# Scan phase: the two block-diagonal score products per unit become one row-tiled product straight from the packed operand, with the buffers, stages and slot tables that go with it

A Trainium2 kernel in raw Bass, reviewed for correctness before it was run.

## The reference

~~~python
import jax, jax.numpy as jnp
from jax import lax
import numpy as np
D_MODEL = 2048
BATCH = 1
SEQ = 512
DEPTH = 1
HEAD_DIM = 64
ATTN_GROUPS = ((128, 1), (512, 4), (2048, 16))
N_ATTN_GROUPS = len(ATTN_GROUPS)
ATTN_HEADS_PER_GROUP = 8
ATTN_HEADS = N_ATTN_GROUPS * ATTN_HEADS_PER_GROUP
ATTN_WIDTH = ATTN_HEADS * HEAD_DIM
ATTN_OUT_WIDTH = ATTN_HEADS_PER_GROUP * HEAD_DIM
ALIBI_MAX_BIAS = 8.0
RWKV_HEADS = 16
RWKV_WIDTH = RWKV_HEADS * HEAD_DIM
DECAY_LORA = 64
ICLR_LORA = 64
GATE_LORA = 160
N_DIRS = 2
N_BRANCHES = 2
RWKV_IN_WIDTH = 3 * RWKV_WIDTH + DECAY_LORA + ICLR_LORA + GATE_LORA
IN_WIDTH = 3 * ATTN_WIDTH + RWKV_IN_WIDTH + N_BRANCHES * D_MODEL
FFN_HIDDEN = -(-8 * D_MODEL // (3 * 256)) * 256
RMS_EPS = 1e-6
GN_EPS = 64e-5
L2_EPS = 1e-12
NEG_INF = -1e30
kernel_name = 'hybrid_dilated_attn_rwkv7_swiglu'
def rms_norm(t, w, eps=RMS_EPS):
    tf = t.astype(jnp.float32)
    return tf * lax.rsqrt(jnp.mean(tf * tf, axis=-1, keepdims=True) + eps) * w.astype(jnp.float32)
def dilated_band_attention(q, k, v, dilation, half, slopes):
    b, s, h, e = q.shape
    n = s // dilation
    nb = -(-n // half)
    n_pad = nb * half
    def to_residue(t):
        return t.reshape(b, n, dilation, h, e).transpose(0, 2, 3, 1, 4)
    def band(t):
        tp = jnp.pad(t, ((0, 0), (0, 0), (0, 0), (half, n_pad - n + half), (0, 0)))
        tp = tp.reshape(b, dilation, h, nb + 2, half, e)
        return jnp.concatenate([tp[:, :, :, :-2], tp[:, :, :, 1:-1], tp[:, :, :, 2:]], axis=-2)
    qb = jnp.pad(to_residue(q), ((0, 0), (0, 0), (0, 0), (0, n_pad - n), (0, 0)))
    qb = qb.reshape(b, dilation, h, nb, half, e)
    kb = band(to_residue(k))
    vb = band(to_residue(v))
    q_idx = jnp.arange(nb)[:, None] * half + jnp.arange(half)[None, :]
    k_idx = jnp.arange(nb)[:, None] * half - half + jnp.arange(3 * half)[None, :]
    rel = k_idx[:, None, :] - q_idx[:, :, None]
    valid = (jnp.abs(rel) <= half) & (k_idx[:, None, :] >= 0) & (k_idx[:, None, :] < n)
    dist = (jnp.abs(rel) * dilation).astype(jnp.float32)
    scores = jnp.einsum('bdhnqe,bdhnke->bdhnqk', qb, kb)
    scores = scores - slopes[None, None, :, None, None, None] * dist
    scores = jnp.where(valid, scores, NEG_INF)
    m = jnp.max(scores, axis=-1, keepdims=True)
    p = jnp.exp(scores - m)
    den = jnp.sum(p, axis=-1, keepdims=True)
    out = jnp.einsum('bdhnqk,bdhnke->bdhnqe', p, vb) / den
    lse = (m + jnp.log(den))[..., 0]
    out = out.reshape(b, dilation, h, n_pad, e)[:, :, :, :n].transpose(0, 3, 1, 2, 4).reshape(b, s, h, e)
    lse = lse.reshape(b, dilation, h, n_pad)[:, :, :, :n].transpose(0, 3, 1, 2).reshape(b, s, h)
    return out, lse
def token_shift_centred(z, mu_prev, mu_next):
    z_prev = jnp.pad(z, ((0, 0), (1, 0), (0, 0)))[:, :-1]
    z_next = jnp.pad(z, ((0, 0), (0, 1), (0, 0)))[:, 1:]
    return z + mu_prev * (z_prev - z) + mu_next * (z_next - z)
def dir_stack(fwd, bwd):
    return jnp.stack([fwd, jnp.flip(bwd, axis=1)])
def rwkv7_bidir_scan(r, w, k, v, kk, a):
    def step(state, inp):
        r_t, w_t, k_t, v_t, kk_t, a_t = inp
        sa = jnp.einsum('zbhvk,zbhk->zbhv', state, -kk_t)
        state = (state * w_t[..., None, :] + sa[..., :, None] * (kk_t * a_t)[..., None, :]
                 + v_t[..., :, None] * k_t[..., None, :])
        y = jnp.einsum('zbhvk,zbhk->zbhv', state, r_t)
        return state, y
    xs = tuple(jnp.moveaxis(t, 2, 0) for t in (r, w, k, v, kk, a))
    init = jnp.zeros(r.shape[:2] + (RWKV_HEADS, HEAD_DIM, HEAD_DIM), jnp.float32)
    _, y = lax.scan(step, init, xs)
    return jnp.moveaxis(y, 0, 2)
def to_heads(t):
    return t.reshape(t.shape[:-1] + (RWKV_HEADS, HEAD_DIM))
def setup_inputs(seed: int = 0) -> dict:
    key = jax.random.key(seed)
    ks = jax.random.split(key, 26)
    f32 = jnp.float32
    def nrm(k, shape, scale):
        return jax.random.normal(k, shape, f32) * scale
    L, C = DEPTH, RWKV_WIDTH
    ramp = jnp.linspace(-6.0, -1.0, C, dtype=f32)
    return {
        'x': nrm(ks[0], (BATCH, SEQ, D_MODEL), 1.0),
        'norm1_w': 1.0 + nrm(ks[1], (L, D_MODEL), 0.05),
        'w_in': nrm(ks[2], (L, D_MODEL, IN_WIDTH), D_MODEL ** -0.5),
        'b_gate': nrm(ks[3], (L, N_BRANCHES, D_MODEL), 0.1),
        'q_norm_w': 1.0 + nrm(ks[4], (L, HEAD_DIM), 0.05),
        'k_norm_w': 1.0 + nrm(ks[5], (L, HEAD_DIM), 0.05),
        'shift_mu_prev': jax.random.uniform(ks[6], (L, RWKV_IN_WIDTH), f32, 0.0, 0.5),
        'shift_mu_next': jax.random.uniform(ks[7], (L, RWKV_IN_WIDTH), f32, 0.0, 0.5),
        'decay_w0': ramp + nrm(ks[8], (L, N_DIRS, C), 0.1),
        'decay_w2': nrm(ks[9], (L, N_DIRS, DECAY_LORA, C), 0.5 * DECAY_LORA ** -0.5),
        'iclr_a0': nrm(ks[10], (L, N_DIRS, C), 0.1),
        'iclr_a2': nrm(ks[11], (L, N_DIRS, ICLR_LORA, C), 0.5 * ICLR_LORA ** -0.5),
        'gate_g2': nrm(ks[12], (L, GATE_LORA, C), GATE_LORA ** -0.5),
        'k_k': 0.85 + nrm(ks[13], (L, C), 0.05),
        'k_a': 1.0 + nrm(ks[14], (L, C), 0.05),
        'r_k': nrm(ks[15], (L, RWKV_HEADS, HEAD_DIM), 0.1),
        'ln_x_w': 1.0 + nrm(ks[16], (L, C), 0.05),
        'ln_x_b': nrm(ks[17], (L, C), 0.02),
        'w_branch_attn': nrm(ks[18], (L, ATTN_OUT_WIDTH, D_MODEL), ATTN_OUT_WIDTH ** -0.5),
        'w_branch_rwkv': nrm(ks[19], (L, C, D_MODEL), C ** -0.5),
        'w_out': nrm(ks[20], (L, D_MODEL, D_MODEL), D_MODEL ** -0.5),
        'norm2_w': 1.0 + nrm(ks[21], (L, D_MODEL), 0.05),
        'w_ffn_gate': nrm(ks[22], (L, D_MODEL, FFN_HIDDEN), D_MODEL ** -0.5),
        'w_ffn_up': nrm(ks[23], (L, D_MODEL, FFN_HIDDEN), D_MODEL ** -0.5),
        'w_ffn_down': nrm(ks[24], (L, FFN_HIDDEN, D_MODEL), FFN_HIDDEN ** -0.5),
    }
def reference(x, norm1_w, w_in, b_gate, q_norm_w, k_norm_w, shift_mu_prev, shift_mu_next,
              decay_w0, decay_w2, iclr_a0, iclr_a2, gate_g2, k_k, k_a, r_k, ln_x_w, ln_x_b,
              w_branch_attn, w_branch_rwkv, w_out, norm2_w, w_ffn_gate, w_ffn_up, w_ffn_down):
    f32 = jnp.float32
    b, s, _ = x.shape
    slopes = jnp.exp2(-ALIBI_MAX_BIAS * jnp.arange(1, ATTN_HEADS + 1, dtype=f32) / ATTN_HEADS)
    slopes = slopes.reshape(N_ATTN_GROUPS, ATTN_HEADS_PER_GROUP)
    cuts = np.cumsum([3 * ATTN_WIDTH, RWKV_IN_WIDTH]).tolist()
    rwkv_cuts = np.cumsum([RWKV_WIDTH, RWKV_WIDTH, RWKV_WIDTH, DECAY_LORA, ICLR_LORA]).tolist()
    for layer in range(DEPTH):
        h_in = rms_norm(x, norm1_w[layer]).astype(x.dtype)
        z = h_in @ w_in[layer]
        z_attn, z_rwkv, z_gate = jnp.split(z, cuts, axis=-1)
        qkv = z_attn.astype(f32).reshape(b, s, 3, N_ATTN_GROUPS, ATTN_HEADS_PER_GROUP, HEAD_DIM)
        q = rms_norm(qkv[:, :, 0], q_norm_w[layer]) * HEAD_DIM ** -0.5
        kq = rms_norm(qkv[:, :, 1], k_norm_w[layer])
        va = qkv[:, :, 2]
        outs, lses = [], []
        for g, (window, dilation) in enumerate(ATTN_GROUPS):
            o_g, lse_g = dilated_band_attention(q[:, :, g], kq[:, :, g], va[:, :, g],
                                                dilation, window // (2 * dilation), slopes[g])
            outs.append(o_g)
            lses.append(lse_g)
        alpha = jax.nn.softmax(jnp.stack(lses), axis=0)
        o_attn = jnp.sum(alpha[..., None] * jnp.stack(outs), axis=0).reshape(b, s, ATTN_OUT_WIDTH)
        zr = token_shift_centred(z_rwkv.astype(f32), shift_mu_prev[layer], shift_mu_next[layer])
        r, k_raw, v_raw, w_lo, a_lo, g_lo = jnp.split(zr, rwkv_cuts, axis=-1)
        w_log = -jax.nn.softplus(-(decay_w0[layer][:, None, None, :]
                                   + jnp.einsum('bsr,zrc->zbsc', jnp.tanh(w_lo), decay_w2[layer]))) - 0.5
        decay = jnp.exp(-jnp.exp(w_log))
        iclr = jax.nn.sigmoid(iclr_a0[layer][:, None, None, :]
                              + jnp.einsum('bsr,zrc->zbsc', a_lo, iclr_a2[layer]))
        gate = jax.nn.sigmoid(g_lo) @ gate_g2[layer]
        kk = to_heads(k_raw * k_k[layer])
        kk = kk / jnp.maximum(jnp.sqrt(jnp.sum(kk * kk, axis=-1, keepdims=True)), L2_EPS)
        k_dir = to_heads(k_raw[None] * (1.0 + (iclr - 1.0) * k_a[layer]))
        r_h, v_h = to_heads(r), to_heads(v_raw)
        decay_h, iclr_h = to_heads(decay), to_heads(iclr)
        wkv = rwkv7_bidir_scan(dir_stack(r_h, r_h), dir_stack(decay_h[0], decay_h[1]),
                               dir_stack(k_dir[0], k_dir[1]), dir_stack(v_h, v_h),
                               dir_stack(kk, kk), dir_stack(iclr_h[0], iclr_h[1]))
        wkv = wkv[0] + jnp.flip(wkv[1], axis=1)
        mu = jnp.mean(wkv, axis=-1, keepdims=True)
        var = jnp.mean(jnp.square(wkv - mu), axis=-1, keepdims=True)
        gn = ((wkv - mu) * lax.rsqrt(var + GN_EPS)).reshape(b, s, RWKV_WIDTH) * ln_x_w[layer] + ln_x_b[layer]
        bonus = jnp.sum(jnp.sum(r_h[None] * k_dir * r_k[layer], axis=-1, keepdims=True) * v_h[None], axis=0)
        o_rwkv = (gn + bonus.reshape(b, s, RWKV_WIDTH)) * gate
        gates = jax.nn.sigmoid(z_gate.astype(f32).reshape(b, s, N_BRANCHES, D_MODEL) + b_gate[layer])
        branch_a = o_attn.astype(x.dtype) @ w_branch_attn[layer]
        branch_b = o_rwkv.astype(x.dtype) @ w_branch_rwkv[layer]
        merged = gates[:, :, 0] * branch_a + gates[:, :, 1] * branch_b
        x = x + merged.astype(x.dtype) @ w_out[layer]
        h2 = rms_norm(x, norm2_w[layer]).astype(x.dtype)
        hid = jax.nn.silu(h2 @ w_ffn_gate[layer]) * (h2 @ w_ffn_up[layer])
        x = x + hid @ w_ffn_down[layer]
    return x
_drawn_inputs = setup_inputs
def setup_inputs(seed=0):
    import zlib
    import numpy as np
    out = dict(_drawn_inputs(seed))
    spreads = {}
    factors = {'b_gate': 4.112,
     'q_norm_w': 8.0,
     'k_norm_w': 8.0,
     'decay_w2': 4.689,
     'iclr_a0': 4.052,
     'k_k': 4.098,
     'k_a': 2.991,
     'ln_x_w': 3.573,
     'ln_x_b': 8.0}
    for name, (base, spread) in spreads.items():
        noise = np.random.default_rng([zlib.crc32(name.encode()), seed]).standard_normal(out[name].shape)
        drawn = base * np.exp(spread * noise) if base else spread * noise
        out[name] = __import__('jax').numpy.asarray(drawn.astype(out[name].dtype))
    for name, factor in factors.items():
        out[name] = (out[name] * factor).astype(out[name].dtype)
    return out
~~~

## The kernel before

This version passed the check below.

Parts that the change does not touch are left out, as marked.

~~~python
from contextlib import ExitStack
import numpy as np
import concourse.bass as bass
from concourse import mybir
F32 = mybir.dt.float32
F32R = mybir.dt.float32r
ALU = mybir.AluOpType
ACT = mybir.ActivationFunctionType
AX = mybir.AxisListType
P = 128
SEQ, D_MODEL = 512, 2048
TT = SEQ // P
KD = D_MODEL // P
HEAD_DIM = 64
ATTN_GROUPS = ((128, 1), (512, 4), (2048, 16))
ATTN_HPG = 8
ATTN_HEADS = 24
ATTN_WIDTH = ATTN_HEADS * HEAD_DIM
RW = 1024
NPAIR = RW // P
DECAY_LORA = ICLR_LORA = 64
GATE_LORA = 160
FFN = 5632
KF = FFN // P
RMS_EPS, GN_EPS, L2_EPS = 1e-6, 64e-5, 1e-12
COL_RKV = 3 * ATTN_WIDTH
COL_LORA = COL_RKV + 3 * RW
COL_G = COL_LORA + DECAY_LORA + ICLR_LORA
COL_GATES = COL_G + GATE_LORA
LORA_COLUMNS = (COL_LORA, COL_G, COL_G + P)
ROW_ATTN, ROW_RKV = 0, 3 * ATTN_WIDTH
ROW_SW = ROW_RKV + 3 * RW
ROW_IC = ROW_SW + 2 * RW
ROW_GATE = ROW_IC + 2 * RW
ROW_MIX = ROW_GATE + RW
ROW_KK = ROW_MIX + 2 * D_MODEL
ROW_BONUS = ROW_KK + RW
ROW_END = ROW_BONUS + RW
CH = 64
NCH = SEQ // CH
NQ = 4
HALF = 32
PARAMS = {}
# ... lines 44 to 50 left out
N_PARAM = _at
N_PARAM_A = PARAMS["w0"][0]
N_PARAM_B = PARAMS["c_self"][0] - N_PARAM_A
ROW_BYTES = 4 * P
class Shared:
    pass
def two_faced(nc, ctx, name, shape):
    with nc.sbuf_tensor(name + "_rounded", shape, F32R) as rounded:
        pass
    return rounded, ctx.enter_context(nc.sbuf_tensor(name + "_plain", shape, F32))
def weight_stream(nc, ctx, g, tag=""):
    g.w_raw = [ctx.enter_context(nc.sbuf_tensor(f"w_raw{s}{tag}", [P, KD, P], F32)) for s in range(2)]
    g.w_hi = [ctx.enter_context(nc.sbuf_tensor(f"w_hi{s}{tag}", [P, KD, P], F32R)) for s in range(2)]
    g.w_lo = [ctx.enter_context(nc.sbuf_tensor(f"w_lo{s}{tag}", [P, KD, P], F32R)) for s in range(2)]
    g.w_landed = [nc.alloc_semaphore(f"w_landed{s}{tag}") for s in range(2)]
    g.w_hi_ready = nc.alloc_semaphore(f"w_hi_ready{tag}")
    g.w_lo_ready = nc.alloc_semaphore(f"w_lo_ready{tag}")
    g.w_used = nc.alloc_semaphore(f"w_used{tag}")
    g.out_ready = nc.alloc_semaphore(f"out_ready{tag}")
    g.out_stored = [nc.alloc_semaphore(f"out_stored{s}{tag}") for s in range(2)]
# ... lines 71 to 87 left out
def split_hi(act, g, n, k, dmas=None):
    act.wait_ge(g.w_landed[n.slot], n.slot_count() if dmas is None else dmas)
    if n.c >= 2:
        act.wait_ge(g.w_used, n.count(2))
    act.copy(g.w_hi[n.slot][:, 0:k, :], g.w_raw[n.slot][:, 0:k, :]).then_inc(g.w_hi_ready, 1)
def split_lo(pool, g, n, k):
# ... lines 94 to 96 left out
    pool.tensor_tensor(g.w_lo[n.slot][:, 0:k, :], g.w_raw[n.slot][:, 0:k, :],
                       g.w_hi[n.slot][:, 0:k, :].bitcast(F32), ALU.subtract).then_inc(g.w_lo_ready, 1)
def products(pe, g, n, ks, bank, hi, lo, start=True, stop=True):
    ins = None
    for j, (kw, ka) in enumerate(ks):
# ... lines 102 to 128 left out
def attention_consts(pool, g, consts):
# ... lines 130 to 133 left out
    for j, (off, dil) in enumerate(((0, 1), (-64, 1), (-P, 1), (0, 4))):
        n = 2 * P if j < 3 else P
        pool.iota(g.dist[:, j, 0:n], base=off * dil, pattern=[[dil, n]], channel_multiplier=-dil,
                  allow_small_or_imprecise_dtypes=True).then_inc(consts, 1)
    pool.iota(g.dist[:, 4, 0:P], base=0, pattern=[[16, P]], channel_multiplier=-16,
              allow_small_or_imprecise_dtypes=True).then_inc(consts, 1)
    for gr in range(3):
        for h in range(ATTN_HPG):
            v = -2.0 ** (-8.0 * (gr * ATTN_HPG + h + 1) / ATTN_HEADS)
            pool.memset(g.slope[:, gr, h:h + 1], v).then_inc(consts, 1)
def attention_windows(pool, g, consts, dist_abs):
    pool.wait_ge(dist_abs, 2)
    pool.wait_ge(consts, 31)
    FAR = 1e33
# ... lines 148 to 160 left out
NUNIT = 2 * 2 * NCH
AHEAD = 4
NSET = AHEAD + 1
DECAY_SCALE = float(np.exp(np.float64(-0.5)))
N_SLAB = 3 * NPAIR
EARLY_GATES = 5
NGATE = 32 - EARLY_GATES
KH = KD // 2
RING = 5
PRE_RAW, PRE_HI, PRE_LO = 4, 3, 2
HS = SEQ // 2
PE_SLOT = (("x1", "u"), ("ab", "v"), ("lx", "u"), ("ak", "v"), ("x3", "u"), ("av", "v"), ("qg", "u"),
           ("bk", "v"), ("yh", "u"), ("akv", "v"), ("ts", "u"))
GATE_SHARE = {"ab": 2, "ak": 2, "av": 3, "bk": 3, "akv": 3, "ts": 3}
DVE_SLOT = (("ab", "v"), ("xadd", "u"), ("ak", "v"), ("decays", "w"), ("qg", "u"), ("operands", "w"), ("state", "u"))
ACT_SLOT = (("x1", "u"), ("wx", "u"), ("ux", "u"), ("at", "v"), ("vt", "v"), ("bt", "v"), ("kt", "v"),
            ("exps", "w"), ("v", "w"), ("st", "u"), ("akv", "v"), ("y", "u"), ("bd", "w"))
SLOTS = range(-AHEAD - 1, NUNIT)
def tiles_before(slot):
    first, last, total = AHEAD + 1, NUNIT - AHEAD, KD * NGATE
    k = slot + first
    if k <= first:
        return KD * max(k, 0)
# ... lines 184 to 187 left out
def tiles_after(slot, name):
    names = list(GATE_SHARE)
    share = sum(GATE_SHARE[x] for x in names[:names.index(name) + 1])
    return tiles_before(slot) + (tiles_before(slot + 1) - tiles_before(slot)) * share // KD
def next_halves(slot):
# ... lines 193 to 196 left out
SOON = 6
def slab_done(slot):
    c, left = slab_end(slot)
    if c >= NGATE or left > tiles_before(slot + 1) - tiles_before(slot):
        return None, False
    return c, left < SOON
def bonus_in(slot):
    b, odd = divmod(slot + AHEAD - 1, 2)
# ... lines 205 to 220 left out
PE_AT, DVE_AT, ACT_AT = (slot_counts(s) for s in (PE_SLOT, DVE_SLOT, ACT_SLOT))
def phase_scan(nc, g, a, zt, yt, nb, yb):
    w_in = a["w_in"].rearrange("l (k p) n -> (l p) k n", p=P)
    with ExitStack() as ctx:
        sb = lambda n, s, d=F32: ctx.enter_context(nc.sbuf_tensor(n, s, d))
        sem = nc.alloc_semaphore
        S2 = range(2)
        bank = [ctx.enter_context(nc.psum_tensor(f"sbank{b}", [P, NQ, P], F32)) for b in range(6)]
        gbank = [ctx.enter_context(nc.psum_tensor(f"gbank{b}", [P, SEQ], F32)) for b in range(2)]
        with ExitStack() as early:
            early.enter_context(nc.sbuf_tensor("before_y", [P, 9 * CH], F32))
            y_early = g.y_early = early.enter_context(nc.sbuf_tensor("y_early", [P, 2 * NQ, SEQ], F32))
        y_loaded = sem("y_loaded")
        ends = sb("g_ends", [P, ROW_BYTES // 2 // (4 * NQ), NQ])
        g_end = [ends[:, i, :] for i in range(NSET + 1)]
        w_lo, w_raw, w_hi = g.ring_lo, g.ring_raw, g.ring_hi
        r_in, k_in, kk_in, sw_in, ic_in, v_in = (sb(n, [P, NQ, CH]) for n in ("r_in", "k_in", "kk_in", "sw_in", "ic_in", "v_in"))
        cum, ex, e_inv, b0 = (sb(n, [P, NQ, CH]) for n in ("cum", "ex", "e_inv", "b0"))
        e_in, e_ex = sw_in, ex
        av, b_bd, k_bd, bk, ak_bd = (sb(n, [P, NQ, P]) for n in ("av", "b_bd", "k_bd", "bk", "ak_bd"))
        n_sb = sb("n_sb", [P, NQ, CH])
        y_sb = sb("y_sb", [P, NQ, CH])
        x1, w_bd, u_bd, qg = (sb(n, [P, NQ, P]) for n in ("x1", "w_bd", "u_bd", "qg"))
        state = [sb(f"state{s}", [P, NQ, P]) for s in S2]
        xar = [sb(f"xar{i}", [P, NQ, 3 * CH]) for i in range(NSET)]
        rb, rk, v_t = ([sb(f"{n}{i}", [P, NQ, P]) for i in range(NSET)] for n in ("rb", "rk", "v_t"))
        low = [sb(f"low{s}", [P, NQ, P]) for s in S2]
        d_bd = [sb(f"d_bd{i}", [P, NQ, P]) for i in range(2)]
        both_blocks = sb("blocks", [2 * HALF, HALF, HALF])
        blocks = [both_blocks[HALF * i:HALF * i + HALF, :, :] for i in range(2)]
# ... lines 251 to 258 left out
        inv_stored = [sem(f"inv_stored{i}") for i in range(2)]
        d_landed = [sem(f"d_landed{i}") for i in range(2)]
        w_landed = [sem(f"gate_w_landed{i}") for i in range(RING)]
        hi_ready, lo_ready, w_used, gate_taken = sem("gate_hi_ready"), sem("gate_lo_ready"), sem("gate_w_used"), sem("gate_taken")
        gate_stored = [sem(f"gate_stored{i}") for i in range(2)]
        b_landed, b_chain, b_summed, b_ready, b_stored = (sem(n) for n in ("b_landed", "b_chain", "b_summed", "b_ready", "b_stored"))
        N_ZERO = 3 + 2 + 2 + 2
        def place(n):
            it, s = divmod(n, 2)
            h, i = divmod(it, NCH)
            return s, h, (i * CH if s == 0 else SEQ - CH - i * CH)
        def ordered(t, s):
            return t[:, :, ::-1] if s else t[:, :, :]
# ... lines 272 to 275 left out
        def bonus_bank(slot):
            c, left = slab_end(slot)
            return gbank[c % 2 if left < SOON else (c + 1) % 2]
        def place_of(h, places):
            return (2 * N_SLOT + h) % places
# ... lines 281 to 283 left out
        def hi_half(h):
            i = place_of(h, RING - 1)
            return w_hi[:, i * KH:(i + 1) * KH, :]
        with nc.Block() as block:
            @block.gpsimd
            def _(pool):
                for t in (b_bd, k_bd, ak_bd, w_bd, u_bd, *d_bd):
                    pool.memset(t[:, :, :], 0.0).then_inc(zeroed, 1)
                for t in low:
                    pool.memset(t[:, :, :], 0.0).then_inc(zeroed, 1)
                for t in v_t:
                    pool.memset(t[:, :, :], 0.0).then_inc(zeroed, 1)
                for it in range(NUNIT // 2):
# ... lines 297 to 314 left out
            def _(sp):
                def load(n):
                    s, h, at = place(n)
                    rows = lambda base: zt[base + h * (NQ * P):base + (h + 1) * (NQ * P), at:at + CH].rearrange("(q p) c -> p q c", p=P)
                    for dst, base in ((sw_in, ROW_SW + s * RW), (kk_in, ROW_KK), (ic_in, ROW_IC + s * RW), (k_in, ROW_RKV + RW),
                                      (r_in, ROW_RKV), (v_in, ROW_RKV + 2 * RW)):
# ... lines 321 to 335 left out
                for slot in SLOTS:
# ... lines 337 to 339 left out
                    if 0 <= v < NUNIT:
                        it, s = divmod(v, 2)
                        sp.wait_ge(taken_dve, DVE_AT["ab", v])
                        sp.dma_start(nb[it % 4, s].rearrange("q p t -> p q t"), n_sb[:, :, :]).then_inc(n_stored, 16)
                        if s == 1:
                            sp.wait_ge(n_stored, 16 * (v + 1))
# ... lines 346 to 362 left out
                    if slot % 2 and 0 <= slot + 1 < NUNIT:
# ... lines 364 to 367 left out
                        for s in S2:
                            n = 2 * it + s
                            if n >= 2:
                                sp.wait_ge(made, PE_AT["x3", n - 2])
                            else:
                                sp.wait_ge(zeroed, N_ZERO)
                            for hb in range(2):
                                src = yb[it % 2, 8 * (2 * hb + s):8 * (2 * hb + s) + 8, :].rearrange("(q e) (i t) -> e i q t", e=2, t=HALF)
                                for e in range(2):
                                    at = CH * e + HALF * hb
                                    sp.dma_start(d_bd[s][at:at + HALF, :, at:at + HALF], src[e]).then_inc(d_landed[s], 16)
                            for e in range(2):
                                at = CH * e
# ... lines 381 to 384 left out
                    if 0 <= w < NUNIT - 1:
                        sp.wait_ge(taken_dve, DVE_AT["operands", w])
                        sp.wait_ge(taken_act, ACT_AT["v", w])
                        load(w + 1)
                    if 0 <= u < NUNIT:
                        s, h, at = place(u)
                        sp.wait_ge(taken_act, ACT_AT["y", u])
                        sp.dma_start(yt[s, h * NQ * P:(h + 1) * NQ * P, at:at + CH].rearrange("(q p) c -> p q c", p=P),
                                     y_sb[:, :, :]).then_inc(y_stored, 16)
                    if u == NUNIT - AHEAD:
                        sp.wait_ge(made, PE_AT["bk", NUNIT - 1])
                        sp.wait_ge(y_stored, 16 * (u + 1))
                        for z in S2:
# ... lines 398 to 406 left out
            def _(act):
# ... lines 408 to 423 left out
                def take_gate(c):
# ... lines 425 to 427 left out
                    act.copy(gate[c % 2][:, :], gbank[c % 2][:, :]).then_inc(gate_taken, 1)
                act.wait_ge(zeroed, N_ZERO)
                for slot in SLOTS:
                    c, soon = slab_done(slot - 1)
# ... lines 432 to 434 left out
                    for name, which in ACT_SLOT:
# ... lines 436 to 444 left out
                        if name == "x1":
                            act.wait_ge(made, PE_AT["x1", n])
                            act.copy(x1[:, :, :], bank[0][:, :, :]).then_inc(taken_act, 1)
                        elif name == "at":
                            act.wait_ge(made, PE_AT["av", n])
                            heads_down(xar[st][:, :, CH:P], bank[4][0:CH, :, :])
                        elif name == "vt":
                            if n == 0:
                                act.wait_ge(zeroed, N_ZERO + NSET)
                            for e in range(2):
                                r = slice(CH * e, CH * e + CH)
                                ins = act.copy(v_t[st][r, :, r], bank[4][CH:P, :, r])
                            ins.then_inc(taken_act, 1)
                        elif name == "bt":
                            act.wait_ge(made, PE_AT["bk", n])
                            heads_down(rb[st][:, :, CH:P], bank[1][0:CH, :, :])
                        elif name == "kt":
                            heads_down(rk[st][:, :, CH:P], bank[1][CH:P, :, :])
                        elif name == "wx":
                            act.wait_ge(made, PE_AT["x3", n])
                            spread(w_bd, bank[0][:, :, CH:P], taken_act)
                        elif name == "ux":
                            spread(u_bd, bank[0][:, :, 0:CH], taken_act)
                        elif name == "exps":
                            act.wait_ge(taken_dve, DVE_AT["decays", n])
                            act.activation(g_end[n % (NSET + 1)], by_scan(cum, s)[:, :, CH - 1], ACT.Exp, scale=-DECAY_SCALE)
                            act.activation(e_in[:, :, :], cum[:, :, :], ACT.Exp, scale=-DECAY_SCALE)
                            act.activation(e_ex[:, :, :], ex[:, :, :], ACT.Exp, scale=-DECAY_SCALE)
                            act.activation(e_inv[:, :, :], cum[:, :, :], ACT.Exp, scale=DECAY_SCALE).then_inc(taken_act, 1)
                        elif name == "v":
                            act.wait_ge(landed, 96 * (n + 1))
                            if n >= 1:
                                act.wait_ge(made, PE_AT["av", n - 1])
                            act.copy(av[:, :, CH:P], ordered(v_in, s)).then_inc(taken_act, 1)
                        elif name == "bd":
                            act.wait_ge(taken_dve, DVE_AT["operands", n])
                            if n >= 1:
                                act.wait_ge(made, PE_AT["ak", n - 1])
                            for e in range(2):
                                r = slice(CH * e, CH * e + CH)
                                act.copy(b_bd[r, :, r], bk[r, :, 0:CH])
                            for e in range(2):
                                r = slice(CH * e, CH * e + CH)
                                ins = act.copy(k_bd[r, :, r], bk[r, :, CH:P])
                            ins.then_inc(taken_act, 1)
                        elif name == "akv":
                            act.wait_ge(made, PE_AT["akv", n])
                            compact(xar[st][:, :, 0:CH], bank[3], taken_act)
                        elif name == "y":
                            act.wait_ge(made, PE_AT["yh", n])
                            if n >= 1:
                                act.wait_ge(y_stored, 16 * n)
                            act.copy(ordered(y_sb, s), bank[0][:, :, 0:CH]).then_inc(taken_act, 1)
                        elif name == "st":
                            act.wait_ge(made, PE_AT["yh", n])
                            spread(w_bd, bank[0][:, :, CH:P], taken_act)
                    for h in next_halves(slot + 1)[:1]:
                        high(h)
                c, soon = slab_done(NUNIT - 1)
                if c is not None and not soon:
                    take_gate(c)
            @block.vector
            def _(dve):
                dve.wait_ge(zeroed, N_ZERO)
                strict = g.order[:, 0:1, :].broadcast_to([P, NQ, CH])
                within = g.order[:, 1:2, :].broadcast_to([P, NQ, CH])
                eyes = g.eyes[:, :].unsqueeze(1).broadcast_to([P, NQ, CH])
                def low_part(h, q):
                    if q == 0 and h >= PRE_HI:
                        dve.wait_ge(hi_ready, h + 1 - PRE_HI)
                    r = slice(q * (KH // 2), (q + 1) * (KH // 2))
                    ins = dve.tensor_tensor(raw_half(w_lo, h)[:, r, :], raw_half(w_raw, h)[:, r, :], hi_half(h)[:, r, :].bitcast(F32), ALU.subtract)
                    if q == 1:
# ... lines 518 to 536 left out
                for slot in SLOTS:
# ... lines 538 to 541 left out
                    for name, which in DVE_SLOT:
# ... lines 543 to 546 left out
                        if name == "state":
                            for h in second:
                                low_part(h, 0)
                        if name == "decays" and b is not None and slab_end(slot)[1] >= SOON:
                            bonus_out(b)
                        if not has_stage(name, n):
                            continue
                        s, st = n % 2, n % NSET
                        h = n // (2 * NCH)
                        if name == "ab":
                            dve.wait_ge(made, PE_AT["ab", n])
                            if n >= 1:
                                dve.wait_ge(n_stored, 16 * n)
                            dve.tensor_tensor(n_sb[:, :, :], bank[1][:, :, 0:CH], strict, ALU.mult)
                            dve.tensor_tensor(rb[st][:, :, 0:CH], bank[1][:, :, CH:P], within, ALU.mult).then_inc(taken_dve, 1)
                        elif name == "xadd":
                            dve.wait_ge(made, PE_AT["lx", n])
                            dve.tensor_tensor(xar[st][:, :, 0:P], xar[st][:, :, 0:P], bank[2][:, :, :], ALU.add).then_inc(taken_dve, 1)
                        elif name == "ak":
                            dve.wait_ge(made, PE_AT["ak", n])
                            for e in range(2):
                                r = slice(CH * e, CH * e + CH)
                                dve.tensor_tensor(ak_bd[r, :, r], bank[3][r, :, 0:CH], strict[r], ALU.mult)
                            dve.tensor_tensor(rk[st][:, :, 0:CH], bank[3][:, :, CH:P], within, ALU.mult).then_inc(taken_dve, 1)
                        elif name == "decays":
                            links = 4 * n
                            dve.wait_ge(landed, 96 * (n + 1))
                            flat = lambda t: t[:, :, :].rearrange("p q c -> p (q c)")
                            sw = flat(sw_in)[:, ::-1] if s else flat(sw_in)
                            dve.tensor_tensor_scan(flat(cum), g.seg[:, :], sw, 0.0, ALU.mult, ALU.add).then_inc(prep_chain, 1)
                            dve.tensor_tensor(b0[:, :, :], kk_in[:, :, :], ic_in[:, :, :], ALU.mult).then_inc(prep_chain, 1)
                            ka = param(g, "k_a", h * NQ, NQ).unsqueeze(2).broadcast_to([P, NQ, CH])
                            dve.wait_ge(prep_chain, links + 2)
                            dve.tensor_tensor(flat(ex), flat(cum), sw, ALU.subtract).then_inc(taken_dve, 1)
# ... lines 581 to 583 left out
                            dve.scalar_tensor_tensor(out=k_in[:, :, :], in0=ic_in[:, :, :], scalar=1.0, in1=k_in[:, :, :],
                                                     op0=ALU.add, op1=ALU.mult).then_inc(prep_chain, 1)
                        elif name == "qg":
                            dve.wait_ge(made, PE_AT["qg", n])
                            dve.tensor_tensor(qg[:, :, 0:CH], xar[st][:, :, P:3 * CH], bank[2][:, :, 0:CH], ALU.add)
                            dve.tensor_tensor(qg[:, :, CH:P], eyes, bank[2][:, :, CH:P], ALU.add).then_inc(taken_dve, 1)
                        elif name == "operands":
                            dve.wait_ge(taken_act, ACT_AT["exps", n])
                            dve.wait_ge(prep_chain, 4 * n + 4)
                            if n >= 1:
                                dve.wait_ge(made, PE_AT["bk", n - 1])
                            if n >= NSET:
                                dve.wait_ge(taken_dve, DVE_AT["qg", n - NSET])
                            t = xar[st]
                            dve.scalar_tensor_tensor(out=t[:, :, CH:P], in0=ordered(kk_in, s), scalar=-1.0, in1=by_scan(e_ex, s),
                                                     op0=ALU.mult, op1=ALU.mult).then_inc(prep_ready, 1)
# ... lines 600 to 602 left out
                            dve.wait_ge(prep_ready, n + 1)
                            dve.tensor_copy(av[:, :, 0:CH], t[:, :, CH:P]).then_inc(taken_dve, 1)
                        elif name == "state":
                            dve.wait_ge(made, PE_AT["ts", n])
                            ge = g_end[n % (NSET + 1)].unsqueeze(2).broadcast_to([P, NQ, P])
                            dve.tensor_tensor(state[s][:, :, :], bank[5][:, :, :], ge, ALU.mult).then_inc(taken_dve, 1)
# ... lines 609 to 615 left out
            def _(pe):
                Q = range(NQ)
# ... lines 618 to 633 left out
                def stage(name, n, s, st):
                    if name == "x1":
                        pe.wait_ge(d_landed[s], 96 * (n // 2 + 1))
                        pe.wait_ge(taken_act, ACT_AT["akv", n])
                        if n >= 1:
                            pe.wait_ge(taken_act, ACT_AT["y", n - 1])
                        for q in Q:
                            ins = pe.matmul(bank[0][:, q, :], d_bd[s][:, q, :], xar[st][:, q, 0:P], start=True, stop=True)
                    elif name == "ab":
                        pe.wait_ge(taken_act, ACT_AT["bd", n])
                        for q in Q:
                            ins = pe.matmul(bank[1][:, q, :], b_bd[:, q, :], xar[st][:, q, CH:3 * CH], start=True, stop=True)
                    elif name == "lx":
                        pe.wait_ge(taken_act, ACT_AT["x1", n])
                        if n >= 1:
                            pe.wait_ge(taken_dve, DVE_AT["qg", n - 1])
                        for q in Q:
                            ins = pe.matmul(bank[2][:, q, :], low[s][:, q, :], x1[:, q, :], start=True, stop=True)
                    elif name == "ak":
                        if n >= 1:
                            pe.wait_ge(taken_act, ACT_AT["akv", n - 1])
                        for q in Q:
                            ins = pe.matmul(bank[3][:, q, :], k_bd[:, q, :], xar[st][:, q, CH:3 * CH], start=True, stop=True)
                    elif name == "x3":
                        pe.wait_ge(taken_dve, DVE_AT["xadd", n])
                        for q in Q:
                            ins = pe.matmul(bank[0][:, q, :], d_bd[s][:, q, :], xar[st][:, q, 0:P], start=True, stop=True)
                    elif name == "av":
                        pe.wait_ge(taken_act, ACT_AT["v", n])
                        if n >= 1:
                            pe.wait_ge(taken_act, ACT_AT["vt", n - 1])
                        for q in Q:
                            ins = pe.transpose(bank[4][:, q, :], av[:, q, :], g.ident[:, :])
                    elif name == "qg":
                        pe.wait_ge(taken_act, ACT_AT["wx", n])
                        for q in Q:
                            ins = pe.matmul(bank[2][:, q, :], w_bd[:, q, :], rb[st][:, q, :], start=True, stop=True)
                    elif name == "bk":
                        pe.wait_ge(taken_dve, DVE_AT["ab", n])
                        for q in Q:
                            ins = pe.transpose(bank[1][:, q, :], bk[:, q, :], g.ident[:, :])
                    elif name == "yh":
                        first = (n // 2) % NCH == 0
                        pe.wait_ge(taken_act, ACT_AT["ux", n])
                        pe.wait_ge(taken_dve, DVE_AT["qg", n])
                        if not first:
                            pe.wait_ge(taken_dve, DVE_AT["state", n - 2])
                        for q in Q:
                            o = bank[0][:, q, :]
                            pe.matmul(o, v_t[st][:, q, :], rk[st][:, q, :], start=True, stop=False)
                            ins = pe.matmul(o, u_bd[:, q, :], rb[st][:, q, :], start=False, stop=first)
                            if not first:
                                ins = pe.matmul(o, state[s][:, q, :], qg[:, q, :], start=False, stop=True)
                    elif name == "akv":
                        pe.wait_ge(taken_dve, DVE_AT["ak", n])
                        pe.wait_ge(taken_act, ACT_AT["vt", n])
                        for q in Q:
                            ins = pe.matmul(bank[3][:, q, :], ak_bd[:, q, :], v_t[st][:, q, :], start=True, stop=True)
                    elif name == "ts":
                        pe.wait_ge(taken_act, ACT_AT["st", n])
                        before = [x for x in (n - 1, n - 2, n - 3) if has_stage("state", x)]
                        if before:
                            pe.wait_ge(taken_dve, DVE_AT["state", before[0]])
                        for q in Q:
                            ins = pe.transpose(bank[5][:, q, :], w_bd[:, q, :], g.ident[:, :])
                    ins.then_inc(made, 1)
                bonuses = [0, 0]
                def sum_bonus(b, slot, taken):
                    pe.wait_ge(b_chain, 4 * b + 4)
                    pe.wait_ge(gate_taken, min(taken, NGATE))
                    pe.matmul(bonus_bank(slot)[:, 0:HS], g.head_ones[:, :], b_in[:, 0, :], start=True, stop=True).then_inc(b_summed, 1)
                for slot in SLOTS:
                    at, b = tiles_before(slot), bonus_in(slot)
                    c, left = slab_end(slot)
                    for name, which in PE_SLOT:
                        n = unit_at(slot, which)
                        if has_stage(name, n):
                            stage(name, n, n % 2, n % NSET)
                        if name == "akv" and b is not None and left < SOON:
                            sum_bonus(b, slot, c + 1)
                            bonuses[c % 2] = b + 1
                        if name in GATE_SHARE:
                            for at in range(at, tiles_after(slot, name)):
                                gate_tile(at, bonuses)
                            at = tiles_after(slot, name)
                        if name == "ak" and b is not None and left >= SOON:
                            sum_bonus(b, slot, c)
                            bonuses[(c + 1) % 2] = b + 1
def rsqrt_newton(eng_wait, dve, y, t, s):
    eng_wait(dve.reciprocal(y, y))
    eng_wait(dve.tensor_tensor(t, y, y, ALU.mult))
    eng_wait(dve.tensor_tensor(t, t, s, ALU.mult))
# ... lines 726 to 731 left out
N_SLOT = G0 + EARLY_GATES
ATT_PER_PAIR = 6
N_ATT = (ATTN_HPG // 2) * ATT_PER_PAIR
NOUT = 3
N_BC = 12
NORMS = [x for x in range(Q0, G0) if (x - Q0) % 3 == 1 or ((x - Q0) % 3 == 0 and x < A0)]
JOBS_A_SLOT = 4
LORA_JOBS = ([("w", z, p) for z in range(2) for p in range(NPAIR)] + [("a", z, p) for z in range(2) for p in range(NPAIR)]
             + [("g", 0, p) for p in range(NPAIR)])
NLOUT = 4
# ... lines 742 to 846 left out
PE_DONE, DVE_DONE, ACT_DONE = (pro_counts(f) for f in (pro_pe, pro_dve, pro_act))
def phase_project(nc, g, a, zt, oat):
    w_in = a["w_in"].rearrange("l (k p) n -> (l p) k n", p=P)
    NP = ATTN_HPG // 2
    H = ATTN_HPG
    NH = 2 * N_SLOT
    with ExitStack() as ctx:
        sb = lambda n, s, d=F32: ctx.enter_context(nc.sbuf_tensor(n, s, d))
        ps = lambda n, s: ctx.enter_context(nc.psum_tensor(n, s, F32))
# ... lines 856 to 859 left out
        with ExitStack() as early:
            eb = lambda n, s, d=F32: early.enter_context(nc.sbuf_tensor(n, s, d))
            lout = eb("lout", [P, NLOUT, SEQ])
            rows_a, rows_b = eb("rows_a", [P, P]), eb("rows_b", [P, P])
            with nc.sbuf_tensor("x_tok", [P, TT, D_MODEL], F32) as x_tok:
# ... lines 865 to 1486 left out
BT = 4
NBLK = KF // BT
NPART = KF
RSLOT = 4
MULTS = ("a12b21", "a11b11", "s1t1", "s2t2", "s3t3", "s4b22", "a22t4")
SUMS = ("t1", "t2", "t3", "t4")
FIRST_PART = 4
CHAIN_BEFORE = {"a12b21": None, "a11b11": None, "s1t1": "a12b21", "s2t2": "a11b11", "s3t3": "s2t2", "s4b22": "s1t1", "a22t4": "s3t3"}
FRESH = ("a12b21", "a11b11", "s1t1")
IN_Y = ("a12b21", "s1t1", "s4b22")
LEFT_OF = {"a11b11": 0, "a22t4": 1, "a12b21": 2, "s1t1": 3, "s2t2": 4, "s3t3": 5, "s4b22": 6}
GOES_TO = {"a12b21": (0, 0), "a11b11": (0, 0), "s1t1": (1, 1), "s2t2": (0, 1), "s3t3": (1, 1), "s4b22": (0, 1), "a22t4": (1, 0)}
# ... lines 1499 to 1518 left out
RIGHT_OF = {"a12b21": "w21", "a11b11": "w11", "s1t1": "t1", "s2t2": "t2", "s3t3": "t3", "s4b22": "w22", "a22t4": "t4"}
def phase_output(nc, g, a, zt, yt, oat, out):
# ... lines 1521 to 1526 left out
    KA, KB = ATTN_HPG * HEAD_DIM // P, RW // P
    SB, SO = KD, 2 * KD
    HT = SEQ // 2
    NCHUNK = 2 * NBLK
    with ExitStack() as ctx:
        sem = nc.alloc_semaphore
        bank = [ctx.enter_context(nc.psum_tensor(f"f_bank{i}", [P, SEQ], F32)) for i in range(8)]
# ... lines 1534 to 1539 left out
        NX = NPAIR
        xin = [plain[:, i, :] for i in range(NX)]
        NP = NPAIR
# ... lines 1543 to 1586 left out
        QA, QB = KD // KA, KD // KB
        FEWER = (KD // QA + KD // QB) // 2 - KD
# ... lines 1589 to 1626 left out
        with nc.Block() as block:
# ... lines 1628 to 1737 left out
            def _(pe):
# ... lines 1739 to 1751 left out
                def mean(p):
                    pe.wait_ge(w_ready, p + 1)
                    if p >= 2:
                        pe.wait_ge(d_ready, p - 1)
                    pe.matmul(bank[4 + p % 2][:, :], g.head_ones[:, :], wkv(p), start=True, stop=True).then_inc(mean_made, 1)
                def variance(p):
                    pe.wait_ge(gsq_ready, p + 1)
# ... lines 1759 to 1777 left out
                for p in range(NP):
                    if p >= 2:
                        pe.wait_ge(gn_chain, p - 1)
                    pe.matmul(bank[4 + p % 2][:, :], from_heads[:, p, :], gy, start=True, stop=True).then_inc(bc_made, 1)
                    branch_slab(7 + p)
                branch_slab(15)
# ... lines 1784 to 2294 left out
def build(nc, a, out):
    g = Shared()
    with ExitStack() as ctx:
        zt = nc.dram_tensor("zt", [ROW_END, SEQ], F32, kind="Internal").ap()
        yt = nc.dram_tensor("yt", [2, RW, SEQ], F32, kind="Internal").ap()
        nb = nc.dram_tensor("nb", [4, 2, NQ, P, CH], F32, kind="Internal").ap()
        yb = nc.dram_tensor("yb", [2, HALF, HALF * HALF], F32, kind="Internal").ap()
        sb = lambda n, s, d=F32: ctx.enter_context(nc.sbuf_tensor(n, s, d))
# ... lines 2303 to 2306 left out
        oat = nc.dram_tensor("oat", [ATTN_HPG * HEAD_DIM // P, P, SEQ], F32, kind="Internal").ap()
        with ExitStack() as c1:
            g.h_hi = c1.enter_context(nc.sbuf_tensor("h_hi", [P, KD, SEQ], F32R))
            g.h_lo = c1.enter_context(nc.sbuf_tensor("h_lo", [P, KD, SEQ], F32R))
            g.ring_lo, g.ring_raw = two_faced(nc, c1, "ring_w", [P, RING * KH, P])
            g.ring_hi = c1.enter_context(nc.sbuf_tensor("ring_w_hi", [P, (RING - 1) * KH, P], F32R))
            g.seg = c1.enter_context(nc.sbuf_tensor("seg", [P, NQ * CH], F32))
            g.order = c1.enter_context(nc.sbuf_tensor("order", [P, 2, CH], F32))
            g.eyes = c1.enter_context(nc.sbuf_tensor("eyes", [P, CH], F32))
            c0 = ctx.enter_context(ExitStack())
            g.dist = c0.enter_context(nc.sbuf_tensor("dist", [P, 5, 2 * P], F32))
            g.sel = c0.enter_context(nc.sbuf_tensor("sel", [ATTN_HPG, ATTN_HPG, HEAD_DIM], F32))
            g.slope = c0.enter_context(nc.sbuf_tensor("slope", [P, ROW_BYTES // 2 // (4 * ATTN_HPG), ATTN_HPG], F32))
# ... lines 2320 to 2333 left out
NAMES = ("x", "norm1_w", "w_in", "b_gate", "q_norm_w", "k_norm_w", "shift_mu_prev", "shift_mu_next", "decay_w0", "decay_w2",
         "iclr_a0", "iclr_a2", "gate_g2", "k_k", "k_a", "r_k", "ln_x_w", "ln_x_b", "w_branch_attn", "w_branch_rwkv", "w_out",
         "norm2_w", "w_ffn_gate", "w_ffn_up", "w_ffn_down")
def kernel(**inputs):
# ... lines 2338 to 2343 left out
    for name in NAMES:
        v = _np.ascontiguousarray(inputs[name])
        arrays[f"in_{name}_dram"] = v
        a[name] = nc.dram_tensor(f"in_{name}_dram", v.shape, _mybir.dt.from_np(v.dtype), kind="ExternalInput").ap()
    out = nc.dram_tensor("out_0_dram", (1, SEQ, D_MODEL), _mybir.dt.float32, kind="ExternalOutput").ap()
# ... lines 2349 to 2352 left out
~~~

## The change

The scan phase used to copy `bk` into two zero-padded block-diagonal operands, `b_bd` and `k_bd`, and run a full-array product for each. The change multiplies each head's 64 partitions of `bk` directly against the same partitions of `xar`, so one `abk` stage yields both score blocks, head 0 in bank 1 and head 1 in bank 3. The ScalarE stage `bd`, both padded buffers and their memsets go away, and the vector stages `ab` and `ak` read the halves of the two banks. The gate-slab tiles that followed `ak` now follow `lx`.

~~~diff
--- before.py
+++ after.py
@@ -168,14 +168,14 @@
 KH = KD // 2
 RING = 5
 PRE_RAW, PRE_HI, PRE_LO = 4, 3, 2
 HS = SEQ // 2
-PE_SLOT = (("x1", "u"), ("ab", "v"), ("lx", "u"), ("ak", "v"), ("x3", "u"), ("av", "v"), ("qg", "u"),
+PE_SLOT = (("x1", "u"), ("abk", "v"), ("lx", "u"), ("x3", "u"), ("av", "v"), ("qg", "u"),
            ("bk", "v"), ("yh", "u"), ("akv", "v"), ("ts", "u"))
-GATE_SHARE = {"ab": 2, "ak": 2, "av": 3, "bk": 3, "akv": 3, "ts": 3}
+GATE_SHARE = {"abk": 2, "lx": 2, "av": 3, "bk": 3, "akv": 3, "ts": 3}
 DVE_SLOT = (("ab", "v"), ("xadd", "u"), ("ak", "v"), ("decays", "w"), ("qg", "u"), ("operands", "w"), ("state", "u"))
 ACT_SLOT = (("x1", "u"), ("wx", "u"), ("ux", "u"), ("at", "v"), ("vt", "v"), ("bt", "v"), ("kt", "v"),
-            ("exps", "w"), ("v", "w"), ("st", "u"), ("akv", "v"), ("y", "u"), ("bd", "w"))
+            ("exps", "w"), ("v", "w"), ("st", "u"), ("akv", "v"), ("y", "u"))
 SLOTS = range(-AHEAD - 1, NUNIT)
 def tiles_before(slot):
     first, last, total = AHEAD + 1, NUNIT - AHEAD, KD * NGATE
     k = slot + first
@@ -236,9 +236,9 @@
         w_lo, w_raw, w_hi = g.ring_lo, g.ring_raw, g.ring_hi
         r_in, k_in, kk_in, sw_in, ic_in, v_in = (sb(n, [P, NQ, CH]) for n in ("r_in", "k_in", "kk_in", "sw_in", "ic_in", "v_in"))
         cum, ex, e_inv, b0 = (sb(n, [P, NQ, CH]) for n in ("cum", "ex", "e_inv", "b0"))
         e_in, e_ex = sw_in, ex
-        av, b_bd, k_bd, bk, ak_bd = (sb(n, [P, NQ, P]) for n in ("av", "b_bd", "k_bd", "bk", "ak_bd"))
+        av, bk, ak_bd = (sb(n, [P, NQ, P]) for n in ("av", "bk", "ak_bd"))
         n_sb = sb("n_sb", [P, NQ, CH])
         y_sb = sb("y_sb", [P, NQ, CH])
         x1, w_bd, u_bd, qg = (sb(n, [P, NQ, P]) for n in ("x1", "w_bd", "u_bd", "qg"))
         state = [sb(f"state{s}", [P, NQ, P]) for s in S2]
@@ -261,9 +261,9 @@
         w_landed = [sem(f"gate_w_landed{i}") for i in range(RING)]
         hi_ready, lo_ready, w_used, gate_taken = sem("gate_hi_ready"), sem("gate_lo_ready"), sem("gate_w_used"), sem("gate_taken")
         gate_stored = [sem(f"gate_stored{i}") for i in range(2)]
         b_landed, b_chain, b_summed, b_ready, b_stored = (sem(n) for n in ("b_landed", "b_chain", "b_summed", "b_ready", "b_stored"))
-        N_ZERO = 3 + 2 + 2 + 2
+        N_ZERO = 1 + 2 + 2 + 2
         def place(n):
             it, s = divmod(n, 2)
             h, i = divmod(it, NCH)
             return s, h, (i * CH if s == 0 else SEQ - CH - i * CH)
@@ -286,9 +286,9 @@
             return w_hi[:, i * KH:(i + 1) * KH, :]
         with nc.Block() as block:
             @block.gpsimd
             def _(pool):
-                for t in (b_bd, k_bd, ak_bd, w_bd, u_bd, *d_bd):
+                for t in (ak_bd, w_bd, u_bd, *d_bd):
                     pool.memset(t[:, :, :], 0.0).then_inc(zeroed, 1)
                 for t in low:
                     pool.memset(t[:, :, :], 0.0).then_inc(zeroed, 1)
                 for t in v_t:
@@ -475,19 +475,8 @@
                             act.wait_ge(landed, 96 * (n + 1))
                             if n >= 1:
                                 act.wait_ge(made, PE_AT["av", n - 1])
                             act.copy(av[:, :, CH:P], ordered(v_in, s)).then_inc(taken_act, 1)
-                        elif name == "bd":
-                            act.wait_ge(taken_dve, DVE_AT["operands", n])
-                            if n >= 1:
-                                act.wait_ge(made, PE_AT["ak", n - 1])
-                            for e in range(2):
-                                r = slice(CH * e, CH * e + CH)
-                                act.copy(b_bd[r, :, r], bk[r, :, 0:CH])
-                            for e in range(2):
-                                r = slice(CH * e, CH * e + CH)
-                                ins = act.copy(k_bd[r, :, r], bk[r, :, CH:P])
-                            ins.then_inc(taken_act, 1)
                         elif name == "akv":
                             act.wait_ge(made, PE_AT["akv", n])
                             compact(xar[st][:, :, 0:CH], bank[3], taken_act)
                         elif name == "y":
@@ -553,22 +542,29 @@
                             continue
                         s, st = n % 2, n % NSET
                         h = n // (2 * NCH)
                         if name == "ab":
-                            dve.wait_ge(made, PE_AT["ab", n])
+                            dve.wait_ge(made, PE_AT["abk", n])
                             if n >= 1:
                                 dve.wait_ge(n_stored, 16 * n)
-                            dve.tensor_tensor(n_sb[:, :, :], bank[1][:, :, 0:CH], strict, ALU.mult)
-                            dve.tensor_tensor(rb[st][:, :, 0:CH], bank[1][:, :, CH:P], within, ALU.mult).then_inc(taken_dve, 1)
+                            for e in range(2):
+                                r = slice(CH * e, CH * e + CH)
+                                dve.tensor_tensor(n_sb[r, :, :], bank[1 + 2 * e][0:CH, :, 0:CH], strict[0:CH], ALU.mult)
+                            for e in range(2):
+                                r = slice(CH * e, CH * e + CH)
+                                ins = dve.tensor_tensor(rb[st][r, :, 0:CH], bank[1 + 2 * e][0:CH, :, CH:P], within[0:CH], ALU.mult)
+                            ins.then_inc(taken_dve, 1)
                         elif name == "xadd":
                             dve.wait_ge(made, PE_AT["lx", n])
                             dve.tensor_tensor(xar[st][:, :, 0:P], xar[st][:, :, 0:P], bank[2][:, :, :], ALU.add).then_inc(taken_dve, 1)
                         elif name == "ak":
-                            dve.wait_ge(made, PE_AT["ak", n])
                             for e in range(2):
                                 r = slice(CH * e, CH * e + CH)
-                                dve.tensor_tensor(ak_bd[r, :, r], bank[3][r, :, 0:CH], strict[r], ALU.mult)
-                            dve.tensor_tensor(rk[st][:, :, 0:CH], bank[3][:, :, CH:P], within, ALU.mult).then_inc(taken_dve, 1)
+                                dve.tensor_tensor(ak_bd[r, :, r], bank[1 + 2 * e][CH:P, :, 0:CH], strict[CH:P], ALU.mult)
+                            for e in range(2):
+                                r = slice(CH * e, CH * e + CH)
+                                ins = dve.tensor_tensor(rk[st][r, :, 0:CH], bank[1 + 2 * e][CH:P, :, CH:P], within[CH:P], ALU.mult)
+                            ins.then_inc(taken_dve, 1)
                         elif name == "decays":
                             links = 4 * n
                             dve.wait_ge(landed, 96 * (n + 1))
                             flat = lambda t: t[:, :, :].rearrange("p q c -> p (q c)")
@@ -638,23 +634,22 @@
                         if n >= 1:
                             pe.wait_ge(taken_act, ACT_AT["y", n - 1])
                         for q in Q:
                             ins = pe.matmul(bank[0][:, q, :], d_bd[s][:, q, :], xar[st][:, q, 0:P], start=True, stop=True)
-                    elif name == "ab":
-                        pe.wait_ge(taken_act, ACT_AT["bd", n])
+                    elif name == "abk":
+                        pe.wait_ge(taken_dve, DVE_AT["operands", n])
+                        if n >= 1:
+                            pe.wait_ge(taken_act, ACT_AT["akv", n - 1])
                         for q in Q:
-                            ins = pe.matmul(bank[1][:, q, :], b_bd[:, q, :], xar[st][:, q, CH:3 * CH], start=True, stop=True)
+                            for e in range(2):
+                                r = slice(CH * e, CH * e + CH)
+                                ins = pe.matmul(bank[1 + 2 * e][:, q, :], bk[r, q, :], xar[st][r, q, CH:3 * CH], start=True, stop=True)
                     elif name == "lx":
                         pe.wait_ge(taken_act, ACT_AT["x1", n])
                         if n >= 1:
                             pe.wait_ge(taken_dve, DVE_AT["qg", n - 1])
                         for q in Q:
                             ins = pe.matmul(bank[2][:, q, :], low[s][:, q, :], x1[:, q, :], start=True, stop=True)
-                    elif name == "ak":
-                        if n >= 1:
-                            pe.wait_ge(taken_act, ACT_AT["akv", n - 1])
-                        for q in Q:
-                            ins = pe.matmul(bank[3][:, q, :], k_bd[:, q, :], xar[st][:, q, CH:3 * CH], start=True, stop=True)
                     elif name == "x3":
                         pe.wait_ge(taken_dve, DVE_AT["xadd", n])
                         for q in Q:
                             ins = pe.matmul(bank[0][:, q, :], d_bd[s][:, q, :], xar[st][:, q, 0:P], start=True, stop=True)
@@ -668,9 +663,9 @@
                         pe.wait_ge(taken_act, ACT_AT["wx", n])
                         for q in Q:
                             ins = pe.matmul(bank[2][:, q, :], w_bd[:, q, :], rb[st][:, q, :], start=True, stop=True)
                     elif name == "bk":
-                        pe.wait_ge(taken_dve, DVE_AT["ab", n])
+                        pe.wait_ge(taken_dve, DVE_AT["ak", n])
                         for q in Q:
                             ins = pe.transpose(bank[1][:, q, :], bk[:, q, :], g.ident[:, :])
                     elif name == "yh":
                         first = (n // 2) % NCH == 0
@@ -715,9 +710,9 @@
                         if name in GATE_SHARE:
                             for at in range(at, tiles_after(slot, name)):
                                 gate_tile(at, bonuses)
                             at = tiles_after(slot, name)
-                        if name == "ak" and b is not None and left >= SOON:
+                        if name == "lx" and b is not None and left >= SOON:
                             sum_bonus(b, slot, c)
                             bonuses[(c + 1) % 2] = b + 1
 def rsqrt_newton(eng_wait, dve, y, t, s):
     eng_wait(dve.reciprocal(y, y))
~~~

## The check

The check is the build for the chip, then a run in the instruction-level simulator with its race detector on. The run must end, and the outputs must be finite and agree with the reference within bounds. The ways it can end:

A. it passes
B. a data race: two accesses to the same memory (SBUF, PSUM or DRAM) that nothing orders, a PSUM bank conflict among them
C. a semaphore race: a wait that different increments can meet, or an increment or clear that is not ordered with a wait and can change what the wait sees
D. deadlock or hang: instructions wait on each other for ever, whether the build finds the cycle, the simulator stops, or the run times out
E. NaN or inf turns up in an output or on the way
F. wrong values: finite, but they differ from the reference by more than the check allows
G. a read of memory that was never written or still holds another tile's data, or an access out of bounds
H. the build refuses the kernel: no space, an operand or instruction that the hardware rules do not allow, or a check of the builder such as low-precision accumulation
I. the chip stops the program with an error

## The review, before the run

**Product and layout.** `bk[r, q, :]` has 64 contraction rows and 128 columns (b, then k). Bank `1 + 2 * e` therefore holds head e's b rows in partitions 0:64 and its k rows in 64:128. `ab` reads `[0:CH]`, `ak` reads `[CH:P]`, and both write partitions `r`. This matches the old result if `g.order` repeats every 64 partitions; its construction is not shown, but the old `strict[r]` use fits.

**Operand rules.** Both matmul operands start at partition 0 or 64. Each vector instruction has one PSUM and one SBUF input at the same start partition. The Trainium skill's PSUM page warns about different row tiles writing one bank and quadrant. Here row tile 0 writes only bank 1 and row tile 64 only bank 3.

**Banks 1 and 3.** `abk(n)` waits for `ACT_AT["akv", n - 1]`, which follows `bt` and `kt` of n-1 in `ACT_SLOT`, so ScalarE has finished with both banks. `bk(n)` and `akv(n)` both wait for `DVE_AT["ak", n]`, the last vector read. `ak` needs no wait of its own because `ab(n)` waited on the same engine. Safe.

**Operands.** `abk` waits for `DVE_AT["operands", n]`, which covers `bk`, `xar` and the vector half of `av`. The next `operands` waits for PE `bk(n-1)`, which is after `abk(n-1)`. `at` overwrites `xar` only after PE `av`. `rb`, `rk` and `ak_bd` are rewritten after `abk(n)`, behind their earlier readers in PE order. Safe.

**Counts.** Memsets before `v_t` are 3 + 2 + 2 = 7, and `N_ZERO` is 7. `GATE_SHARE` still sums to 16 in PE order. `ab` and `ak` still increment once each. No new wait cycle: PE `x1` already waits for a later ScalarE stage of the previous slot. A leftover `"bd"` or PE `"ak"` key in the omitted lines would fail the build; none is visible.

**SBUF placement, the least trusted place.** `y_early` is allocated behind `before_y`, then both are released, so it lies over the tensors allocated next. `two_faced` depends on the same reuse of addresses. `before_y` is 9·64·4 = 2304 bytes and `y_early` is 8·512·4 = 16384, so it covers bytes 2304 to 18688 per partition.

- Before: `ends` 256; six inputs to 6400; `cum`, `ex`, `e_inv`, `b0` to 10496; `av` to 12544; `b_bd` to 14592; `k_bd` to 16640; `bk` to 18688. The overlay covered exactly `kk_in` through `bk`. That is why SP waits on `PE_AT["bk", NUNIT-1]`, the last reader of `bk`.
- After: `av` to 12544; `bk` to 14592; `ak_bd` to 16640; `n_sb` to 17664; `y_sb` to 18688. Removing 4096 bytes slides `ak_bd`, `n_sb` and `y_sb` under `y_early`, whose placement did not change.

The load is issued at `if u == NUNIT - AHEAD`, slot 28. Its body is omitted, but the `y_loaded` semaphore, the `for z in S2` loop and the shape `2 * NQ` by `SEQ` say that it fills `y_early` with the finished half of `yt`.

Its waits still cover two of the three newcomers. `y_stored >= 16 * 29` implies `yh(28)`, after `akv(31)`, so `ak_bd` is dead. SP has already waited for the last `n_stored`.

`y_sb` is not dead. ScalarE writes it for units 29, 30 and 31, waiting only for PE `yh` and `y_stored >= 16 * n`. For unit 29 that is the same 16·29 that releases the load. Nothing orders the load's write of bytes 17664 to 18688 against unit 29's `act.copy(ordered(y_sb, s), ...)`. The race detector should report this pair. Without it, either the last part of `y_early` or the stored scan outputs would be wrong.

Chances: A 3, B 81, C 1, D 2, E 1, F 6, G 2, H 3, I 1.

Forecast: B

## The result

The version failed with a data race.

~~~text
RaceCondition: Single-core race (core 0)
WRITE(y_sb) without proper synchronization with prior op WRITE(y_early) that updates y_loaded to 32, but this WRITE only waited on y_loaded >= 0 since its last clear or decrement (16 increments before that are not counted). The prior op is SDMA packets on HWDGE queue of SP (qSPDynamicHW) engines 0,1,2,3,4,5,6,7,8,9,10,11,12,13,14,15 (#1011 on engine 0).
Prior Instruction I-10704 :  SP DMACopy out=[dt.float32@y_early_set+2048:[[4096, 128], [512, 4], [1, 512]]] in=[dt.float32@yt_set+524288:[[512, 128], [65536, 4], [1, 512]]] queue=qSPDynamicHW mode=Copy oob_is_err=True cce_op=AluOpType.bypass single_packet=False ant_dge_precooked=True  update:S[y_loaded]+=16
Current Instruction I-12018 : ACT TensorCopy wait:S[y_stored]>=464 out=[dt.float32@y_sb_set+63:[[256, 128], [64, 4], [-1, 64]]] in=[dt.float32@sbank0_set:[[512, 128], [128, 4], [1, 64]]]  update:S[scan_taken_act]++1
~~~

## The repair

A later version passed the same check. Against the failing version:

~~~diff
--- before.py
+++ after.py
@@ -232,18 +232,19 @@
             y_early = g.y_early = early.enter_context(nc.sbuf_tensor("y_early", [P, 2 * NQ, SEQ], F32))
         y_loaded = sem("y_loaded")
         ends = sb("g_ends", [P, ROW_BYTES // 2 // (4 * NQ), NQ])
         g_end = [ends[:, i, :] for i in range(NSET + 1)]
         w_lo, w_raw, w_hi = g.ring_lo, g.ring_raw, g.ring_hi
         r_in, k_in, kk_in, sw_in, ic_in, v_in = (sb(n, [P, NQ, CH]) for n in ("r_in", "k_in", "kk_in", "sw_in", "ic_in", "v_in"))
         cum, ex, e_inv, b0 = (sb(n, [P, NQ, CH]) for n in ("cum", "ex", "e_inv", "b0"))
         e_in, e_ex = sw_in, ex
         av, bk, ak_bd = (sb(n, [P, NQ, P]) for n in ("av", "bk", "ak_bd"))
+        sb("rest_of_y_early", [P, 2 * NQ, P])
         n_sb = sb("n_sb", [P, NQ, CH])
         y_sb = sb("y_sb", [P, NQ, CH])
         x1, w_bd, u_bd, qg = (sb(n, [P, NQ, P]) for n in ("x1", "w_bd", "u_bd", "qg"))
         state = [sb(f"state{s}", [P, NQ, P]) for s in S2]
         xar = [sb(f"xar{i}", [P, NQ, 3 * CH]) for i in range(NSET)]
         rb, rk, v_t = ([sb(f"{n}{i}", [P, NQ, P]) for i in range(NSET)] for n in ("rb", "rk", "v_t"))
         low = [sb(f"low{s}", [P, NQ, P]) for s in S2]
         d_bd = [sb(f"d_bd{i}", [P, NQ, P]) for i in range(2)]
         both_blocks = sb("blocks", [2 * HALF, HALF, HALF])
~~~

## Why

**The fault.** The fault lies in SBUF placement. The new scores are not involved. `y_early` is allocated behind `before_y`, both are released, and the tensors that follow are laid over the same addresses. With tensors placed one after another:

- `before_y` takes 9·64·4 = 2304 bytes per partition.
- `y_early` takes 8·512·4 = 16384, so it covers 2304 to 18688.

Before the change, `ends`, the six inputs, the four chain tensors, `av`, `b_bd`, `k_bd` and `bk` ended at exactly 18688. Everything from `ak_bd` on lay beyond `y_early`.

The line `av, bk, ak_bd = (sb(n, [P, NQ, P]) for n in ("av", "bk", "ak_bd"))` removes two tensors of 2048 bytes. The later ones slide down by 4096:

- `ak_bd` to 14592–16640
- `n_sb` to 16640–17664
- `y_sb` to 17664–18688

**How the message arises.** The load into `y_early` is issued under `if u == NUNIT - AHEAD`, so u = 28, after `sp.wait_ge(y_stored, 16 * (u + 1))`, which is 464. The ScalarE copy in the message waits for `S[y_stored]>=464`. By `act.wait_ge(y_stored, 16 * n)` that is unit n = 29. Its reversed output, starting at offset 63 with step -1, fits an odd unit.

The store of unit 28 thus releases both the load and the next write of `y_sb`. Nothing makes ScalarE wait for `y_loaded`; the checker sees only `y_loaded >= 0`.

The DMA named starts at `y_early_set+2048`, the second direction's half, bytes 10496 to 18688. `y_sb` is its last 1024 bytes. Units 30 and 31 write `y_sb` as well.

**The repair.** One line does it: `sb("rest_of_y_early", [P, 2 * NQ, P])`, 8·128·4 = 4096 bytes between `ak_bd` and `n_sb`. It covers 16640 to 20736, so `n_sb`, `y_sb` and all later tensors return to their addresses from before the change. The part of `y_early` past 16640 now lies under a tensor nobody uses. This removes the bytes that `n_sb` and `y_sb` shared with `y_early` and so cures the fault; it does not merely silence the check. The diff has no other changed line.

`ak_bd` stays under `y_early`. Its last use, `akv` of unit 31, should be over when the load starts, and the repaired version passed with it there.

By the arithmetic 2048 bytes of padding would clear `y_early`. Ordering the load after the last store of `y_sb` would also remove the pair, but would give up the early load. Neither was run.

**Not settled.** The message prints no addresses and stops at the first pair. The offsets rest on in-order placement, which the repair agrees with. Whether `n_sb` in its shifted place would have raced too is not shown; the printed waits say it would not. The body of the load and the stage offsets are omitted, and no output values from the failing version are shown.

## On a chip

Yes, very probably: by the code, units 29 to 31 write `y_sb` over bytes the load fills, so unless the load happened to fill those bytes after the last store had read `y_sb`, either the end of `y_early` holds scan outputs of those units or the load overwrites `y_sb` before it is stored, and nothing in the printed code would raise an error. This rests on the code and on the Trainium skill's page on DMA bandwidth and descriptors, by which only the full completion count tells that a transfer has landed; no chip run is shown.

## The review in hindsight

The review was right in both letter and place. It first closed the changed product, banks 1 and 3, the operands and the counts. It then asked what deleting two buffers does to everything allocated after them.

The deciding step was the byte sum: "Removing 4096 bytes slides `ak_bd`, `n_sb` and `y_sb` under `y_early`, whose placement did not change." It then took the newcomers one by one and found that for unit 29 the wait is "the same 16·29 that releases the load". The message shows that number, 464, and that pair of tensors.

Reading the omitted load from the semaphore name, the loop and the shape of `y_early` was an inference, and the message bore it out: the DMA copies from `yt` into `y_early` and raises `y_loaded`. There is no real flaw in the reasoning to name.

## What to carry to other kernels

When a change removes or resizes an SBUF buffer, redo the byte offsets of every tensor allocated after it, above all where a tensor is deliberately laid over others by releasing its space early. The waits guarding such an overlay were chosen for the tensors that lay under it when they were written, and may or may not cover others; each tensor that moves in needs its own last access checked against the overlay's first write. That two accesses are released by the same semaphore value does not order them with each other. If the layout is meant to stay, padding of the removed size restores the addresses of the tensors allocated after the padding; those between the removed buffer and the padding still move.
